# A change to a kernel

A Trainium2 kernel in raw Bass for eight cores. Each change is traced through the code before it is run; then its result is given, and at the end why.

## The inputs

From the reference program:

~~~python
D_MODEL = 1024
BATCH = 8
SEQ = 2048
DEPTH = 1
D_CONV = D_MODEL // 2
CONV_WIDTH = 3
N_HEADS = 8
N_KV_HEADS = 2
HEAD_DIM = 64
D_ATTN = N_HEADS * HEAD_DIM
IDX_HEADS = 8
IDX_DIM = 64
TOPK_MAX = 256
Q_BLOCK = 128
N_BRANCH = 2
D_FF = 4 * D_MODEL
LN_EPS = 1e-5
ALPHA = (2 * DEPTH) ** 0.25
BETA = (8 * DEPTH) ** -0.25
IN_SIZES = (D_CONV, D_CONV, D_CONV,
            N_HEADS * HEAD_DIM, N_KV_HEADS * HEAD_DIM, N_KV_HEADS * HEAD_DIM,
            IDX_HEADS * IDX_DIM, IDX_DIM, IDX_HEADS,
            N_BRANCH * D_MODEL)
D_IN = sum(IN_SIZES)
def setup_inputs(seed: int = 0) -> dict:
    key = jax.random.key(seed)
    ks = jax.random.split(key, 16)
    f32 = jnp.float32
    nrm = lambda k, shape, scale: jax.random.normal(k, shape, f32) * scale
    x = jax.random.normal(ks[0], (BATCH, SEQ, D_MODEL), f32)
    w_in = nrm(ks[1], (DEPTH, D_MODEL, D_IN), D_MODEL ** -0.5)
    conv_w = nrm(ks[2], (DEPTH, CONV_WIDTH, D_CONV), CONV_WIDTH ** -0.5)
    idx_k_norm_g = 1.0 + nrm(ks[3], (DEPTH, IDX_DIM), 0.02)
    idx_k_norm_b = nrm(ks[4], (DEPTH, IDX_DIM), 0.02)
    w_branch = nrm(ks[5], (DEPTH, N_BRANCH, D_CONV, D_MODEL), BETA * D_CONV ** -0.5)
    w_o = nrm(ks[6], (DEPTH, D_MODEL, D_MODEL), BETA * D_MODEL ** -0.5)
    ln1_g = 1.0 + nrm(ks[7], (DEPTH, D_MODEL), 0.02)
    ln1_b = nrm(ks[8], (DEPTH, D_MODEL), 0.02)
    w_up = nrm(ks[9], (DEPTH, D_MODEL, D_FF), BETA * D_MODEL ** -0.5)
    w_down = nrm(ks[10], (DEPTH, D_FF, D_MODEL), BETA * D_FF ** -0.5)
    ln2_g = 1.0 + nrm(ks[11], (DEPTH, D_MODEL), 0.02)
    ln2_b = nrm(ks[12], (DEPTH, D_MODEL), 0.02)
    return {"x": x, "w_in": w_in, "conv_w": conv_w,
            "idx_k_norm_g": idx_k_norm_g, "idx_k_norm_b": idx_k_norm_b,
            "w_branch": w_branch, "w_o": w_o, "ln1_g": ln1_g, "ln1_b": ln1_b,
            "w_up": w_up, "w_down": w_down, "ln2_g": ln2_g, "ln2_b": ln2_b}
~~~

## The kernel

This version passes the check below. Parts that the changes do not touch are left out, as marked.

~~~python
import numpy as np
import ml_dtypes
import concourse.bass as bass
import concourse.mybir as mybir
from concourse.bass_utils import run_bass_kernel_spmd
F32 = mybir.dt.float32
BF16 = mybir.dt.bfloat16
ALU = mybir.AluOpType
AF = mybir.ActivationFunctionType
AX = mybir.AxisListType
S = 2048
D = 1024
NT = S // 128
NCH = D // 128
DFF = 4096
NF = DFF // 128
ALPHA = 2.0 ** 0.25
LN_EPS = 1e-5
TOPK = 256
NIT = 10
NEG = -1.0e30
KEEP = 3.0e38
PAIRS = 7
RELUS = 4
C_B, C_C, C_U, C_Q, C_K, C_V, C_QI, C_KI, C_GA, C_GB = 0, 512, 1024, 1536, 2048, 2176, 2304, 2816, 2888, 3912
KB = 1024
class Signal:
    def __init__(self, nc, name, counts):
        self.title = name
        self.sem = nc.alloc_semaphore(name)
        self.count = 0
        self.known = name in counts
        self.counts = counts.setdefault(name, {})
    def on(self, event, by=1):
        self.count += by
        self.counts[event] = self.count
        return self.sem, by
    def name(self, event):
        self.counts[event] = self.count
    def at(self, event):
        if self.known and event not in self.counts and min([x for x in event if isinstance(x, int)], default=0) >= 0:
            raise KeyError((self.title, event))
        return self.sem, self.counts.get(event, 0)
    def all(self, events):
        return self.sem, max(self.at(e)[1] for e in events)
    def now(self):
        return self.sem, self.count
class Engine:
    def __init__(self, eng):
        self.eng = eng
        self.passed = {}
    def wait_ge(self, sem, count):
        if count > self.passed.get(sem.num, 0):
            self.passed[sem.num] = count
            self.eng.wait_ge(sem, count)
class Bank:
    def __init__(self, psum, number, before):
        self.f32 = psum[:, number * 512:(number + 1) * 512]
        self.bf16 = self.f32.bitcast(BF16)
        self.number = number
        self.before = before
        self.freed = []
    def free(self, signal, event):
        self.freed.append((signal.title, event))
class Banks:
    def __init__(self, nc, released, planned):
        self.psum = nc.alloc_psum_tensor("psum", [128, 4096], F32)
        self.planned = planned
        self.groups = {}
        self.latest = {}
        self.released = released
    def take(self, group):
        b = self.planned[group]
        before = self.latest.get(b)
        self.latest[b] = group
        self.groups[group] = Bank(self.psum, b, self.released.get(before, ()))
        return self.groups[group]
    def of(self, group):
        return self.groups[group]
    def both(self, group, n):
        b = self.groups[group].number
        return self.psum[:, b * 512:b * 512 + 1024].rearrange("p (g n) -> p g n", g=2)[:, :, 0:n]
RING = 4
GROUP = 1
def ix_cols(i, kc):
    return min(512, 128 * (i + 1) - kc * 512)
def at_cols(m, j):
    return 512 * (m + 1) - max(512 * m, 128 * j)
def n_kc(i):
    return (128 * (i + 1) + 511) // 512
IX = [(p, kc, hh) for p in range(1, PAIRS + 1) for kc in range(n_kc(2 * p)) for hh in range(4)]
IX_AT = {x: n for n, x in enumerate(IX)}
AT = [(m, hp, j) for m in range(4) for hp in range(4) for j in range(4 * m + 4)]
AT_AT = {x: n for n, x in enumerate(AT)}
def at_all(kind, ms):
    return [(kind, m, hp, j) for m in ms for hp in range(4) for j in range(0, 4 * m + 4, GROUP if kind == "pv" else 1)]
def ixa_all(m):
    return [("ixa", 2 * p + t, kc, hh) for p, kc, hh in IX for t in range(2) if p // 2 == m]
MERGE = [(dc, m) for m in range(4) for dc in range(NCH)]
GATE_AT = {(dc, m): 4 * dc + m for dc in range(NCH) for m in range(4)}
MERGE_AT = {x: n for n, x in enumerate(MERGE)}
def merge_all(kinds, ms=range(4), dcs=range(NCH)):
    return [(kind, dc, m) for kind in kinds for m in ms for dc in dcs]
def ym_all():
    return [("ym", m, hp) for m in range(4) for hp in range(4)]
def proj_all():
    return [(kind, j, 3) for kind in ("qi", "q") for j in range(4)] + [("ki", 3), ("kit", 3), ("k", 3), ("v", 3)]
PRE = [(name, i) for name, n in (("w_p", 4), ("w_o", 4), ("w_up", 16), ("w_dn", 16)) for i in range(n)]
def pre_all(name):
    return [("pre",) + x for x in PRE if x[0] == name]
def gates_all(ms=range(4), dcs=range(NCH)):
    return [(kind, dc, m) for kind in ("ga", "gb") for m in ms for dc in dcs]
def conv_all(ms=range(4)):
    return [(kind, j, m) for kind in ("cc", "cu", "cb") for j in range(4) for m in ms]
def masks_all():
    return [("mask", i) for i in range(2, NT)]
def wup_after(n):
    if n < 4:
        return gates_all([n]) + conv_all([n])
    return [("up", (n - 4) // 8, (n - 4) % 8 * 4 + x) for x in range(4)]
def wdn_after(q):
    if q < 3:
        return [("mk", i, j0) for i in (14, 15) for j0 in (0, 8)]
    if q < 6:
        return merge_all(["pp"])
    return [("wo", t) for t in range(NT)]
def slot(i, kc, hh):
    return (2 * IX_AT[i // 2, kc, hh] + i % 2) % RELUS
def ixb_before(i, kc, hh):
    return ("ixb",) + before(IX, IX_AT[i // 2, kc, hh], RELUS // 2)
def before(table, n, back):
    return table[n - back] if n >= back else (n - back,)
def pv_before(m, hp, j):
    x = before(AT, AT_AT[m, hp, j], RING)
    return ("pv",) + (x[:2] + (x[2] // GROUP * GROUP,) if len(x) > 1 else x)
def proj_units(m):
    units = [("ki", m)] + [("qi", j, m) for j in range(4)] + [("kn", m), ("kit", m)]
    return units + [("q", j, m) for j in range(4)] + [("k", m), ("v", m)]
def index_units(p):
    tiles = (2 * p, 2 * p + 1)
    units = [("dw", i) for i in tiles]
    for kc in range(n_kc(2 * p)):
        for kind in ("ixa", "rl"):
            units += [(kind, i, kc, hh) for hh in range(4) for i in tiles]
        units += [("ixb", p, kc, hh) for hh in range(4)] + [("ixe", i, kc) for i in tiles]
    return units + [("range", i) for i in tiles]
def bisect_units(p):
    units = []
    for it in range(NIT):
        units += [("bis", 2 * p, it), ("bis", 2 * p + 1, it)]
    for i in (2 * p, 2 * p + 1):
        units += [("mask", i)] + [("mk", i, j0) for j0 in range(0, i + 1, 8)]
    return units
def attention_units(m):
    units = []
    for hp in range(4):
        for j0 in range(0, 4 * m + 4, GROUP):
            units += [("sc", m, hp, j) for j in range(j0, j0 + GROUP)] + [("pv", m, hp, j0)]
        units += [("dn", m, hp), ("ym", m, hp)]
    return units
def conv_units():
    units = [("cw", 0), ("cw", 1)]
    for j in range(4):
        for m in range(4):
            units += [("cc", j, m), ("cu", j, m), ("cb", j, m)]
        if j < 2:
            units.append(("cw", j + 2))
    return units
def gate_units():
    units = [("gw", 0), ("gw", 1), ("gw", 2)]
    for dc in range(NCH):
        for m in range(4):
            units += [("ga", dc, m), ("gb", dc, m), ("gs", dc, m)]
        if dc + 3 < NCH:
            units.append(("gw", dc + 3))
    return units
def merge_units(m):
    units = []
    for dc in range(NCH):
        units += [("gl", dc, m), ("pp", dc, m)]
    return units
def norm_units(tiles):
    units = []
    for t in tiles:
        units += [("wo", t), ("ln", t), ("lh", t), ("nb", t), ("hT", t)]
        if t + 3 < NT:
            units.append(("xr", t + 3))
    return units
def all_units():
# ... lines 190 to 199 left out
    units += [("load", "w_p"), ("wdn", 0), ("wdn", 1), ("wdn", 2)] + [("wup", n) for n in range(4)]
    units += merge_units(0) + [("load", "w_o"), ("load", "lnp1"), ("xr", 0), ("xr", 1), ("xr", 2)]
    for m in range(1, 4):
        units += merge_units(m) + norm_units(range(4 * m - 4, 4 * m))
# ... lines 204 to 213 left out
class Part:
    def __init__(self, engine, unit, us, after, take, frees, lag, mb):
        self.engine, self.unit, self.us, self.after = engine, unit, us, after
        self.take, self.frees, self.lag, self.mb = take, frees, lag, mb
def mm(n):
    return n / 2400 + 0.005
def act_us(n):
    return 0.09 + n / 1200
def dve_us(n):
    return 0.08 + n / 960
def evict_us(n, packed=1):
    return act_us(n), 0.08 + n / (960 * packed)
def parts_of(u):
    kind = u[0]
    out = []
    def all_on(engine, units):
        return [(engine, x) for x in units]
    def part(engine, us, after=(), take=(), frees=(), lag=0.0, mb=0.0):
        out.append(Part(engine, u, us, [a for a in after if min([x for x in a[1] if isinstance(x, int)], default=0) >= 0], take, frees, lag, mb))
    if kind == "const":
        part("sp", 3.5, lag=6.0)
        part("dve", 4.0)
    elif kind == "xl":
        part("pool", 2.2 if u[1] == 0 else 0.9, lag=2.0, mb=1.0)
    elif u == ("load", "w_kw"):
        part("pool", 0.6, lag=2.0, mb=0.15)
    elif u == ("load", "w_qi"):
        part("pool", 2.2, lag=2.0, mb=1.0)
    elif kind == "ki":
        m = u[1]
# ... lines 244 to 259 left out
        after = [("pe", u)] + free
# ... lines 261 to 263 left out
    elif u == ("load", "w_q"):
        part("pool", 3.2, lag=2.0, mb=1.5)
    elif kind == "dw":
        i = u[1]
# ... lines 268 to 278 left out
        after = [("any", ("rl", i, kc, hh)) for i in tiles] + [("pool", ("dw", i)) for i in tiles]
# ... lines 280 to 284 left out
        after = [("pe", ("ixb", i // 2, kc, 3))]
# ... lines 286 to 294 left out
        after = [("pool", ("bis", i, it - 1)), ("dve", ("range", i))]
# ... lines 296 to 310 left out
        after = [("any", ("q", hp, m)), ("any", ("k", j // 4)), ("pe", pv_before(m, hp, j))]
# ... lines 312 to 315 left out
    elif kind == "pv":
        _, m, hp, j = u
        after = [("dve", ("sc", m, hp, x)) for x in range(j, j + GROUP)] + [("any", ("v", x // 4)) for x in range(j, j + GROUP)]
        if j > 0:
            after.append(("pe", ("pv", m, hp, j - GROUP)))
        part("pe", sum(2 * mm(at_cols(m, x)) + 0.02 for x in range(j, j + GROUP)), after, take=[("acc", m, hp, 0), ("acc", m, hp, 1)] if j == 0 else [])
    elif kind == "dn":
        _, m, hp = u
        n = 4 * m + hp
        part("dve", 1.85, [("pe", ("pv", m, hp, 4 * m + 4 - GROUP)), ("dve", ("ym", (n - 1) // 4, (n - 1) % 4))])
    elif kind == "ym":
        part("dve", 0.62, [("dve", ("dn",) + u[1:])], frees=[("acc",) + u[1:] + (g,) for g in range(2)])
    elif kind == "cw":
        j = u[1]
        part("pool", 1.0, all_on("pe", gates_all()) if j < 2 else [("pe", ("cb", j - 2, 3))], lag=2.0, mb=0.75)
    elif kind in ("cc", "cu", "cb"):
        j, m = u[1:]
        n = 4 * j + m
        last, back = ((n - 1) // 4, (n - 1) % 4), ((n - 2) // 4, (n - 2) % 4)
        part("pe", 8 * mm(512), [("pool", ("cw", j))] + ([("pe", ("cb",) + last), ("sp", ("gs", 7, 0)), ("sp", ("gs", 7, 1)), ("sp", ("gs", 7, 2)), ("sp", ("gs", 7, 3)), ("pe", ("ixb", 7, 3, 3))] + all_on("pe", ixa_all(2) + ixa_all(3)) if kind == "cc" else [("pe", ({"cu": "cc", "cb": "cu"}[kind], j, m))]), take=[u])
        if kind == "cc":
            part("any", evict_us(512), [("pe", u), ("act", ("cu",) + back), ("dve", ("cb",) + back), ("dve", ("cu",) + last)], frees=[u])
        elif kind == "cu":
            part("dve", 0.72, [("pe", u), ("any", ("cc", j, m)), ("dve", ("cu",) + last)], frees=[u])
            part("act", 0.72, [("dve", u), ("dve", ("cb",) + back)])
        elif kind == "cb":
            part("dve", 2.4, [("pe", u), ("act", ("cu", j, m))], frees=[u])
    elif kind == "pre":
        n = PRE.index(u[1:])
        part("pool", 1.0, [("pool", ("bis", 3 + 3 * n // 10, 3 * n % 10))], lag=2.0, mb=0.5)
    elif u == ("load", "w_p"):
        part("sp", 1.1, all_on("dve", masks_all()) + all_on("pool", pre_all("w_p")), lag=2.0, mb=1.0)
    elif u == ("load", "w_o"):
        part("sp", 0.2, all_on("dve", at_all("sc", [3])) + all_on("pool", pre_all("w_o")), lag=2.0, mb=1.0)
    elif u == ("load", "lnp1"):
        part("sp", 0.2, all_on("pe", at_all("pv", [3])), lag=2.0, mb=1.0)
    elif kind == "gw":
        dc = u[1]
        part("pool", 1.0, all_on("pe", gates_all(dcs=[dc - 3]) if dc > 2 else proj_all()), lag=2.0, mb=0.5)
    elif kind in ("ga", "gb"):
        dc, m = u[1:]
        n = GATE_AT[dc, m]
        part("pe", 8 * mm(512), [("pool", ("gw", dc)), ("pool", ("xl", m)), ("sp", ("gs", (n - 4) // 4, (n - 4) % 4))], take=[u])
        part("act", act_us(512), [("pe", u), ("sp", ("gs", (n - 4) // 4, (n - 4) % 4))], frees=[u])
    elif kind == "gs":
        part("sp", 0.55, [("act", ("ga",) + u[1:]), ("act", ("gb",) + u[1:])], lag=4.0, mb=0.28)
    elif kind == "gl":
        dc, m = u[1:]
        q = MERGE_AT[dc, m]
        after = [("sp", ("gs", dc, m)), ("pool", ("pp",) + before(MERGE, q, 4))]
        if q == 1:
            after += [("dve", ("cb", 3, 2)), ("dve", ("cb", 3, 3))]
        elif q == 2:
            after += all_on("dve", at_all("sc", [2]))
        elif q < 4:
            after.append(("pe", ("ixb", 7, 3, 3)))
        part("sp", 0.55, after, lag=2.0, mb=0.28)
    elif kind == "pp":
        dc, m = u[1:]
        n = MERGE_AT[dc, m]
        after = [("sp", ("load", "w_p")), ("pe", ("pp",) + before(MERGE, n, 1))] + [("dve", ("ym", m, hp)) for hp in range(4)] + [("dve", ("cb", j, m)) for j in range(4)]
        part("pe", 8 * mm(512), after, take=[u + (0,), u + (1,)])
        part("dve", 1.2, [("pe", u), ("sp", ("gl", dc, m))], frees=[u + (0,), u + (1,)])
        part("pool", 1.34, [("dve", u)] + (all_on("dve", at_all("sc", [2])) if m == 0 else [("dve", ("cb", 3, 2)), ("dve", ("cb", 3, 3))] if m < 3 else all_on("pe", at_all("sc", [3]))))
    elif kind == "xr":
        part("sp", 0.55, [("act", ("ln", u[1] - 3)), ("sp", ("load", "lnp1"))], lag=2.0, mb=0.5)
    elif kind == "wo":
        t = u[1]
        part("pe", 16 * mm(512), [("sp", ("load", "w_o"))] + [("pool", ("pp", dc, t // 4)) for dc in range(NCH)], take=[u + (0,), u + (1,)])
        part("dve", 2.8, [("pe", u), ("sp", ("xr", t)), ("act", ("ln", t - 2))], frees=[u + (0,), u + (1,)])
    elif kind == "ln":
        t = u[1]
        part("pool", 1.15, [("dve", ("wo", t))])
        part("dve", 0.28, [("pool", u)])
        part("act", 1.16, [("dve", u), ("sp", ("lh", t - 3)), ("act", ("nb", t - 3))] + all_on("dve", ym_all()))
    elif kind == "lh":
        part("dve", 1.3, [("act", ("ln", u[1])), ("sp", ("load", "lnp1"))])
        part("pool", 2.45, [("dve", u)])
        part("sp", 0.55, [("pool", u)], lag=2.0, mb=0.5)
    elif kind == "nb":
        part("act", 1.03, [("pool", ("lh", u[1])), ("pe", ("hT", u[1] - 2))] + all_on("pe", merge_all(["pp"], [0])))
    elif kind == "hT":
        part("pe", 0.5, [("act", ("nb", u[1]))], take=[u])
        part("any", evict_us(1024, 2), [("pe", u)], frees=[u])
    elif kind == "wup":
        n = u[1]
        part("sp", 0.55, all_on("pe", wup_after(n)) + all_on("pool", pre_all("w_up")), lag=2.0, mb=0.56)
    elif kind == "wdn":
        q = u[1]
        part("sp", 0.55, all_on("pe", wdn_after(q)) + (all_on("dve", masks_all()) if q < 3 else all_on("pool", merge_all(["pp"])) if q == 5 else []) + all_on("pool", pre_all("w_dn")), lag=2.0, mb=0.56)
    elif u == ("load", "lnp2"):
        part("sp", 0.2, all_on("pool", [("lh", t) for t in range(NT)]), lag=2.0, mb=1.0)
    elif kind == "up":
        _, g, f = u
        part("pe", 8 * mm(512), [("sp", ("wup", g * 8 + f // 4)), ("pe", ("down", g - 1, 2))] + [("any", ("hT", 4 * g + t)) for t in range(4)], take=[u])
        n = g * NF + f
        part("act", act_us(512), [("pe", u), ("dve", ("up", (n - 3) // NF, (n - 3) % NF))] + (all_on("pe", merge_all(["pp"])) if n < 3 else []), frees=[u])
        part("dve", 0.42, [("act", u)] + ([("pe", ("down", g - 1, t)) for t in range(4)] if g else all_on("pool", merge_all(["pp"]))))
    elif kind == "hr":
        t = u[1]
        part("sp", 0.55, [("act", ("l2", t - 3))] if t > 2 else [("sp", ("lh", t))] + all_on("act", [("ln", x) for x in range(NT)]), lag=2.0, mb=0.5)
    elif kind == "down":
        _, g, t = u
        part("pe", 64 * mm(512), all_on("dve", [("up", g, f) for f in range(NF)]) + all_on("sp", [("wdn", q) for q in range(8)]), take=[u + (0,), u + (1,)])
        part("dve", 2.8, [("pe", u), ("sp", ("hr", 4 * g + t)), ("act", ("l2", 4 * g + t - 2))], frees=[u + (0,), u + (1,)])
    elif kind == "l2":
        t = u[1]
        part("pool", 1.15, [("dve", ("down", t // 4, t % 4))])
        part("dve", 0.28, [("pool", u)])
        part("act", 1.16, [("dve", u)] + ([("sp", ("l3", t - 3))] if t > 2 else [("sp", ("lh", x)) for x in range(NT - 3, NT)] + [("act", ("nb", x)) for x in range(NT - 3, NT)]))
    elif kind == "l3":
        part("dve", 2.45, [("act", ("l2", u[1])), ("sp", ("load", "lnp2"))])
        part("sp", 0.55, [("dve", u)], lag=2.0, mb=0.5)
    else:
        raise ValueError(kind)
    return out
DMA_RATE = 0.18
SAME_SHAPE = 20
BANKS = {"sc": (0, 1, 2, 3), "ixl": (0, 1, 2, 3), "acc": (4, 5, 6, 7), "sacc": (4, 5, 6, 7)}
URGENT = ("bis", "mask", "mk", "range", "ixe", "dn", "ym", "dw")
EARLY = ("const", "xl", "x", "ki", "kn", "kit", "qi", "q", "k", "v", "ixa", "ixb", "sc", "pv", "cc", "cu", "cb", "mk")
def shape_of(unit):
    return {"sc": "quarters", "ixa": "quarters", "ixb": "quarters", "pv": "columns"}.get(unit[0], "whole")
class Plan:
    def __init__(self):
        units = all_units()
        rank, parts = {}, {}
        for n, u in enumerate(units):
            for x in parts_of(u):
                parts[x.engine, u] = x
# ... lines 446 to 465 left out
        while any(open_.values()):
            soonest, began = float("inf"), False
            for e in self.order:
# ... lines 469 to 501 left out
                end = now + us
                lag = x.lag
                if x.mb:
                    channel = max(channel, now) + x.mb / DMA_RATE
                    lag += max(channel - end, 0.0)
                for g in x.frees:
                    bank_free[self.bank[g]] = end + 0.2
# ... lines 509 to 512 left out
                for f in followers.get(best, ()):
                    wait = end + lag + (0.0 if e == "pe" and f[0] == "pe" else 0.28)
                    ready[f] = max(ready[f], wait)
                    left[f] -= 1
# ... lines 517 to 528 left out
    def choose(groups, bank_free, now):
        if groups and groups[0][0] in ("sc", "ixl"):
            pairs = [(b, b + 1) for b in (0, 2) if bank_free[b] <= now and bank_free[b + 1] <= now]
            return min(pairs, key=lambda x: max(bank_free[x[0]], bank_free[x[1]]), default=None)
        taken = []
        for g in groups:
            usable = [b for b in BANKS.get(g[0], range(8)) if bank_free[b] <= now and b not in taken]
            if not usable:
                return None
            taken.append(min(usable, key=lambda b: bank_free[b]))
        return taken
class Ctx:
    pass
def declare(nc, counts, released, plan):
# ... lines 543 to 545 left out
    def din(name, shape, dt=F32):
        return nc.dram_tensor(name, list(shape), dt, kind="ExternalInput").ap()
    k.x_d = din("x", [S, D])
    k.x_t_d = din("x_t", [4, 4, 128, 1024])
    k.w_kw_d = din("w_kw", [128, 576])
    k.w_qi_d = din("w_qi", [4, 128, 1024])
    k.w_q_d = din("w_q", [4, 128, 1024])
    k.w_k_d = din("w_k", [128, 1024])
    k.w_v_d = din("w_v", [128, 1024])
    k.w_cv_d = din("w_cv", [4, 128, 3072])
    k.w_g_d = din("w_g", [8, 128, 2048])
    k.convw_d = din("conv_w_t", [128, 12])
    k.ikg_d = din("ikg", [128, 64])
    k.ikb_d = din("ikb", [128, 64])
    k.w_br_d = din("w_branch", [2, 128, 4096])
    k.w_o_d = din("w_o", [2, 128, 4096])
    k.ln1g_d = din("ln1g", [128, D])
    k.ln1b_d = din("ln1b", [128, D])
    k.w_up_d = din("w_up", [8, 128, 4096])
    k.w_down_d = din("w_down", [8, 128, 4096])
    k.ln2g_d = din("ln2g", [128, D])
    k.ln2b_d = din("ln2b", [128, D])
    k.ident_d = din("ident", [128, 128], BF16)
    k.ident2_d = din("ident2", [128, 64], BF16)
    k.negtri_d = din("negtri", [128, 128])
    k.triT_d = din("triT", [128, 128], BF16)
    k.pow2_d = din("pow2", [128, 2 * NIT])
    k.out_d = nc.dram_tensor("out", [S, D], F32, kind="ExternalOutput").ap()
    k.pre = {name: nc.dram_tensor(name + "_b", [n, 128, 4096], BF16, kind="Internal").ap() for name, n in (("w_p", 2), ("w_o", 2), ("w_up", 8), ("w_dn", 8))}
    k.h_scr = nc.dram_tensor("h_scr", [S, D], F32, kind="Internal").ap()
    k.g_scr = nc.dram_tensor("g_scr", [32, 128, 1024], F32, kind="Internal").ap()
    base = (int(nc.sbuf_base) + 255) // 256 * 256
    nc.alloc_sbuf_tensor("slab", [128, int(nc.sbuf_usable_end) - base - 64], mybir.dt.uint8)
    def at(offset, name, shape, dt):
        t = nc.alloc_sbuf_tensor_at(name, [128] + list(shape), dt, offset=base + int(offset))
        return t[tuple(slice(None) for _ in range(len(shape) + 1))]
    k.ident = at(0, "ident", [128], BF16)
    k.ident2 = at(3840, "ident2", [64], BF16)
    k.triT = at(256, "triT", [128], BF16)
    k.negtri = at(512, "negtri", [128], F32)
    k.pow2 = at(1024, "pow2", [2 * NIT], F32)
    k.convw = at(1152, "convw", [12], F32)
    k.half = at(1216, "half", [4], F32)
    k.ikg = at(1280, "ikg", [64], F32)
    k.ikb = at(1536, "ikb", [64], F32)
    k.wi = at(1792, "wi", [NT, 8], F32)
    k.sm = [[at(2304 + 256 * (2 * i + e), "tk%d%d" % (i, e), [64], F32) for e in range(2)] for i in range(2)]
    k.st = [at(3328 + 128 * i, "st%d" % i, [24], F32) for i in range(2)]
    k.mv = [at(3584 + 64 * i, "mv%d" % i, [16], F32) for i in range(2)]
    k.rden = at(3712, "rden", [16], F32)
    k.kn = at(4 * KB, "kn", [4, 64], F32)
    k.kn2 = at(5 * KB, "kn2", [4, 128], BF16)
    k.xT = [at((6 + 8 * m) * KB, "xT%d" % m, [NCH, 512], BF16) for m in range(4)]
    k.kiT2 = at(38 * KB, "kiT2", [S], BF16)
    k.qiT = [at((42 + 4 * i) * KB, "qiT%d" % i, [4, 512], BF16) for i in range(2)]
    k.qT = [at(o * KB, "qT%d" % m, [4, 512], BF16) for m, o in enumerate((50, 54, 82, 50))]
    k.kT = at(58 * KB, "kT", [S], BF16)
    k.V = at(62 * KB, "V", [NT, 128], BF16)
    k.ones = at(66 * KB, "ones", [64], BF16)
    k.y_bT = [at((70 + 4 * m) * KB, "y_bT%d" % m, [4, 512], BF16) for m in range(4)]
    k.maskT = [at((86 + 12 * i) * KB, "maskT%d" % i, [12 + 4 * i, 512], BF16) for i in range(2)]
    k.score = [at((114 + 8 * i) * KB, "score%d" % i, [S], F32) for i in range(4)]
    k.junk = [at((146 + 4 * e) * KB, "junk%d" % e, [S], BF16) for e in range(2)]
    k.rtmp = at(154 * KB, "rtmp", [RELUS, 2, 512], BF16)
    k.dw = [at((162 + i) * KB, "dw%d" % i, [8, 64], BF16) for i in range(2)]
    k.ptile = at(166 * KB, "ptile", [RING, 2, 512], BF16)
    k.dturn = at(182 * KB, "dturn", [512], F32)
    k.rcb = at(184 * KB, "rcb", [512], F32)
    k.w_qi = [at((186 + 2 * j) * KB, "w_qi%d" % j, [NCH, 128], BF16) for j in range(4)]
    k.w_q = [at((194 + 2 * j) * KB, "w_q%d" % j, [NCH, 128], BF16) for j in range(4)]
    k.w_k = at(202 * KB, "w_k", [NCH, 128], BF16)
    k.w_v = at(204 * KB, "w_v", [NCH, 128], BF16)
    k.w_kw = at(206 * KB, "w_kw", [NCH, 72], BF16)
    k.w_cv = [at((186 + 6 * i) * KB, "w_cv%d" % i, [3, NCH, 128], BF16) for i in range(2)]
    k.vpad = [at(198 * KB + 2080 * i, "vpad%d" % i, [514], F32) for i in range(2)]
    k.cacc = [at(198 * KB + 4160 + 2048 * i, "cacc%d" % i, [512], F32) for i in range(2)]
    k.w_gs = [at((186 + 4 * i) * KB, "w_gs%d" % i, [2, NCH, 128], BF16) for i in range(3)]
    k.sgs = [at(o * KB, "sgs%d" % i, [2, 512], F32) for i, o in enumerate((198, 202, 174, 178))]
    k.w_p = [at((114 + 8 * s) * KB, "w_p%d" % s, [2, 4, 512], BF16) for s in range(2)]
    k.y_aT = [at(o * KB, "y_aT%d" % m, [4, 512], BF16) for m, o in enumerate((38, 42, 46, 154))]
    k.sgr = [at(o * KB, "sgr%d" % i, [2, 512], F32) for i, o in enumerate((162, 202, 94, 158))]
    k.mT = [at(o * KB, "mT%d" % m, [NCH, 512], BF16) for m, o in enumerate((86, 186, 194, 50))]
    k.w_o = [at((98 + 8 * half) * KB, "w_o%d" % half, [NCH, 512], BF16) for half in range(2)]
    k.lng = at(58 * KB, "lng", [D], F32)
    k.lnb = at(62 * KB, "lnb", [D], F32)
    k.xr = [at(o * KB, "xr%d" % i, [D], F32) for i, o in enumerate((66, 166, 170))]
    k.nn = [at((174 + 4 * i) * KB, "nn%d" % i, [D], F32) for i in range(3)]
    k.nbt = [at((70 + 2 * i) * KB, "nbt%d" % i, [D], BF16) for i in range(2)]
    k.hT = k.mT
    k.wup = [at(o * KB, "wup%d" % i, [NCH, 512], BF16) for i, o in enumerate((6, 14, 22, 30))]
    k.w_dn = [at(o * KB, "w_dn%d" % i, [4, D], BF16) for i, o in enumerate((130, 138, 146, 114, 122, 154, 98, 106))]
    k.upT = [at(o * KB + 1024 * i, "upT%d_%d" % (o, i), [512], BF16) for o, n in ((74, 12), (38, 4), (46, 4), (94, 4), (162, 4), (202, 4)) for i in range(n)]
    k.rt = [at((42 + i) * KB, "rt%d" % i, [512], BF16) for i in range(3)]
    k.ps = Banks(nc, released, plan.bank)
    k.signals = {}
    def signal(name):
        k.signals[name] = Signal(nc, name, counts)
        return k.signals[name]
    k.pe_done = signal("pe_done")
    k.act_done = signal("act_done")
    k.dve_done = signal("dve_done")
    k.pool_done = signal("pool_done")
    k.const_in = signal("const_in")
    k.x_in = [[signal("x_in%d%d" % (m, i)) for i in range(4)] for m in range(4)]
    k.qi_in = [signal("qi_in%d" % j) for j in range(4)]
    k.q_in = [signal("q_in%d" % j) for j in range(4)]
    k.p_in = signal("p_in")
    k.w_in_s = {n: signal("in_" + n) for n in ("w_kw", "w_k", "w_v", "w_o", "lnp1", "lnp2")}
    k.pre_in = {name: signal("pre_" + name) for name in k.pre}
    k.cv_in = [signal("cv_in%d" % i) for i in range(2)]
    k.w_dn_in = [signal("w_dn_in%d" % i) for i in range(8)]
    k.wup_in = [signal("wup_in%d" % i) for i in range(4)]
    k.gs_out = [signal("gs_out%d" % i) for i in range(4)]
    k.gl_in = [signal("gl_in%d" % i) for i in range(4)]
    k.gw_in = [signal("gw_in%d" % i) for i in range(3)]
    k.xr_in = [signal("xr_in%d" % i) for i in range(3)]
    k.h_out = [signal("h_out%d" % i) for i in range(3)]
    k.hr_in = [signal("hr_in%d" % i) for i in range(3)]
    k.o_out = [signal("o_out%d" % i) for i in range(3)]
    def by(unit):
        return k.dve_done if plan.who.get(unit) == "dve" else k.act_done
    k.by = by
    return k
def pe_program(k, units):
    nc, ps, by = k.nc, k.ps, k.by
    pe = Engine(nc.tensor)
    done, act, dve, pool = k.pe_done, k.act_done, k.dve_done, k.pool_done
    def bank(group):
        b = ps.take(group)
        for signal, event in b.before:
            pe.wait_ge(*k.signals[signal].at(event))
        return b
    def project(group, p, w, x, n=NCH):
        for c in range(n):
            i = nc.tensor.matmul(p, w(c), x[:, c, :], start=(c == 0), stop=(c == n - 1))
        i.then_inc(*done.on(group))
    for u in units:
# ... lines 683 to 772 left out
        elif kind == "pv":
            _, m, hp, j0 = u
            if j0 == 0:
                for s in range(2):
                    bank(("acc", m, hp, s))
            pe.wait_ge(*dve.at(("ones",)))
            for j in range(j0, j0 + GROUP):
                n = at_cols(m, j)
                pe.wait_ge(*by(("v", j // 4)).at(("v", j // 4)))
                pe.wait_ge(*dve.at(("sc", m, hp, j)))
                for s in range(2):
                    for g in range(2):
                        i = nc.tensor.matmul(ps.of(("acc", m, hp, s)).f32[64 * g:64 * g + 64, 512 - n:512], k.ones if s else k.V[:, j, 64 * g:64 * g + 64],
                                             k.ptile[:, AT_AT[m, hp, j] % RING, g, 0:n], start=(j == 0), stop=(j == 4 * m + 3))
            i.then_inc(*done.on(u))
        elif kind in ("cc", "cu", "cb"):
# ... lines 789 to 801 left out
        elif kind == "pp":
            dc, m = u[1:]
            for s, y in enumerate((k.y_aT[m], k.y_bT[m])):
                b = bank(u + (s,))
                pe.wait_ge(*k.p_in.at("in"))
# ... lines 807 to 850 left out
def act_program(k, units):
# ... lines 852 to 854 left out
    for u in units:
# ... lines 856 to 912 left out
        elif kind == "sc":
# ... lines 914 to 917 left out
            act.wait_ge(*pe.at(pv_before(m, hp, j)))
            nc.scalar.activation(out=k.ptile[:, a % RING, :, 0:n], in_=ps.both(u + (0,), n), func=AF.Exp, scale=0.125).then_inc(*done.on(("exp", m, hp, j)))
            for g in range(2):
                ps.of(u + (g,)).free(done, ("exp", m, hp, j))
        elif kind == "cc":
# ... lines 923 to 927 left out
            for i in range(4):
                act.wait_ge(*k.gs_out[i].at(("out", 28 + i)))
            nc.scalar.copy(out=k.vpad[n % 2][:, 2:514], in_=ps.of(u).f32).then_inc(*done.on(u))
            ps.of(u).free(done, u)
# ... lines 932 to 937 left out
        elif kind in ("ga", "gb"):
# ... lines 939 to 941 left out
            act.wait_ge(*pe.at(u))
            act.wait_ge(*k.gs_out[n % 4].at(("out", n - 4)))
            act.wait_ge(*pe.all(proj_all()))
            nc.scalar.activation(out=k.sgs[n % 4][:, s, :], in_=ps.of(u).f32, func=AF.Tanh, scale=0.5).then_inc(*done.on(u))
            ps.of(u).free(done, u)
        elif kind == "ln":
            t = u[1]
            mv = k.mv[t % 2]
# ... lines 950 to 985 left out
def dve_program(k, units):
# ... lines 987 to 989 left out
    def stats(r, st, mv, name, t, before):
        for q in range(2):
            v.wait_ge(*done.at(("res" + name, t, q)))
            nc.vector.bn_stats(out=st[:, q * 6:(q + 1) * 6], in_=r[:, q * 512:(q + 1) * 512]).then_inc(*done.on(("st" + name, t)))
        v.wait_ge(*done.now())
        v.wait_ge(*act.at(before))
        nc.vector.bn_aggr(out=mv[:, 0:2], in_=st[:, 0:12]).then_inc(*done.on(("var" + name, t)))
    def scaled_mean(mv, name, t):
        v.wait_ge(*pool.at(("rstd" + name, t)))
        nc.vector.scalar_tensor_tensor(out=mv[:, 4:5], in0=mv[:, 0:1], scalar=-1.0, in1=mv[:, 2:3], op0=ALU.mult,
                                       op1=ALU.mult).then_inc(*done.on(("nmr" + name, t)))
    def residual(t, name, alpha, banks, loaded):
        r = k.xr[t % 3]
        for half in range(2):
            b = ps.of(banks + (half,))
            v.wait_ge(*pe.at(banks + (half,)))
            v.wait_ge(*loaded)
            nc.vector.scalar_tensor_tensor(out=r[:, half * 512:(half + 1) * 512], in0=r[:, half * 512:(half + 1) * 512], scalar=alpha,
                                           in1=b.f32, op0=ALU.mult, op1=ALU.add).then_inc(*done.on(("res" + name, t, half)))
            b.free(done, ("res" + name, t, half))
    for u in units:
        kind = u[0]
        if kind == "const":
            nc.vector.memset(k.ones, 1.0).then_inc(*done.on(("ones",)))
            nc.vector.memset(k.half, -0.5).then_inc(*done.on(("half",)))
            v.wait_ge(*k.const_in.at("all"))
# ... lines 1016 to 1144 left out
        elif kind == "sc":
            _, m, hp, j = u
            n = at_cols(m, j)
            pt = k.ptile[:, AT_AT[m, hp, j] % RING, :, 0:n]
            v.wait_ge(*done.at(("mask0",)))
            for i_ in range(max(2, 4 * m), 4 * m + 4):
# ... lines 1151 to 1163 left out
        elif kind == "dn":
            _, m, hp = u
            n = 4 * m + hp
            v.wait_ge(*pe.at(("pv", m, hp, 4 * m + 4 - GROUP)))
            v.wait_ge(*done.at(("ym", (n - 1) // 4, (n - 1) % 4)))
            nc.vector.transpose(out=k.dturn, in_=ps.of(("acc", m, hp, 1)).f32).then_inc(*done.on(("turn", m, hp)))
# ... lines 1170 to 1179 left out
        elif kind == "cc":
# ... lines 1181 to 1186 left out
            for i in range(4):
                v.wait_ge(*k.gs_out[i].at(("out", 28 + i)))
            nc.vector.tensor_copy(out=k.vpad[n % 2][:, 2:514], in_=ps.of(u).f32).then_inc(*done.on(u))
            ps.of(u).free(done, u)
# ... lines 1191 to 1228 left out
        elif kind == "wo":
            t = u[1]
            residual(t, "1", 2.0 * ALPHA, u, k.xr_in[t % 3].at(("in", t)))
            stats(k.xr[t % 3], k.st[t % 2], k.mv[t % 2], "1", t, ("ln", t - 2))
        elif kind == "ln":
            scaled_mean(k.mv[u[1] % 2], "1", u[1])
        elif kind == "lh":
            t = u[1]
            v.wait_ge(*act.at(("ln", t)))
            v.wait_ge(*k.w_in_s["lnp1"].at("in"))
            nc.vector.tensor_tensor(out=k.nn[t % 3], in0=k.nn[t % 3], in1=k.lng, op=ALU.mult).then_inc(*done.on(u))
        elif kind == "hT":
# ... lines 1241 to 1268 left out
def pool_program(k, units):
# ... lines 1270 to 1272 left out
    def load(dst, src, signal, event="in"):
        nc.gpsimd.dma_start(out=dst, in_=src).then_inc(*signal.on(event, 16))
    def rstd(mean_var, var_out, out, eps, event):
        nc.gpsimd.tensor_scalar(out=var_out, in0=mean_var, scalar1=eps, scalar2=None, op0=ALU.add).then_inc(*done.on(event))
        p.wait_ge(*done.now())
        p.wait_ge(*dve.at(("half",)))
        nc.gpsimd.tensor_tensor(out=out, in0=var_out, in1=k.half[:, 0:out.shape[-1]], op=ALU.pow).then_inc(*done.on(event))
    for u in units:
# ... lines 1281 to 1344 left out
        elif kind == "pp":
# ... lines 1346 to 1355 left out
            nc.gpsimd.tensor_tensor(out=k.mT[m][:, dc, :], in0=k.sgr[q % 4][:, 0, :], in1=k.sgr[q % 4][:, 1, :], op=ALU.add).then_inc(*done.on(u))
        elif kind in ("ln", "l2"):
            t = u[1]
            name, eps = ("1", 4.0 * LN_EPS) if kind == "ln" else ("2", LN_EPS)
            mv = k.mv[t % 2]
            p.wait_ge(*dve.at(("var" + name, t)))
            rstd(mv[:, 1:2], mv[:, 3:4], mv[:, 2:3], eps, ("rstd" + name, t))
        elif kind == "lh":
            t = u[1]
            p.wait_ge(*dve.at(u))
            p.wait_ge(*k.w_in_s["lnp1"].at("in"))
            nc.gpsimd.tensor_tensor(out=k.nn[t % 3], in0=k.nn[t % 3], in1=k.lnb, op=ALU.add).then_inc(*done.on(u))
def sp_program(k, units):
    nc, by = k.nc, k.by
    sp = Engine(nc.sync)
    pe, act, dve, pool = k.pe_done, k.act_done, k.dve_done, k.pool_done
    def load(dst, src, signal, event="in"):
        nc.sync.dma_start(out=dst, in_=src).then_inc(*signal.on(event, 16))
    for u in units:
        kind = u[0]
        if kind == "const":
            for dst, src in ((k.ident, k.ident_d), (k.ident2, k.ident2_d), (k.ikg, k.ikg_d), (k.ikb, k.ikb_d), (k.triT, k.triT_d), (k.negtri, k.negtri_d), (k.pow2, k.pow2_d), (k.convw, k.convw_d)):
                nc.sync.dma_start(out=dst, in_=src).then_inc(*k.const_in.on("all", 16))
        elif kind == "gs":
            dc, m = u[1:]
            n = GATE_AT[dc, m]
            sp.wait_ge(*act.at(("ga", dc, m)))
            sp.wait_ge(*act.at(("gb", dc, m)))
            nc.sync.dma_start(out=k.g_scr[n].rearrange("p (s n) -> p s n", s=2), in_=k.sgs[n % 4]).then_inc(*k.gs_out[n % 4].on(("out", n), 16))
        elif kind == "gl":
            dc, m = u[1:]
            n, q = GATE_AT[dc, m], MERGE_AT[dc, m]
            sp.wait_ge(*k.gs_out[n % 4].at(("out", n)))
            sp.wait_ge(*pool.at(("pp",) + before(MERGE, q, 4)))
            if q == 1:
                sp.wait_ge(*dve.all([("cb", 3, 2), ("cb", 3, 3)]))
            elif q == 2:
                sp.wait_ge(*dve.all(at_all("sc", [2])))
            elif q < 4:
                sp.wait_ge(*pe.at(("ixb", 7, 3, 3)))
            nc.sync.dma_start(out=k.sgr[q % 4], in_=k.g_scr[n].rearrange("p (s n) -> p s n", s=2)).then_inc(*k.gl_in[q % 4].on(("in", q), 16))
        elif u == ("load", "w_p"):
            sp.wait_ge(*dve.all(masks_all()))
            sp.wait_ge(*k.pre_in["w_p"].all(pre_all("w_p")))
            for s in range(2):
                load(k.w_p[s], k.pre["w_p"][s].rearrange("p (h c n) -> p h c n", h=2, c=4), k.p_in)
        elif u == ("load", "w_o"):
            sp.wait_ge(*dve.all(at_all("sc", [3])))
            sp.wait_ge(*k.pre_in["w_o"].all(pre_all("w_o")))
            for half in range(2):
                load(k.w_o[half], k.pre["w_o"][half].rearrange("p (c n) -> p c n", c=NCH), k.w_in_s["w_o"])
        elif kind == "wup":
            n = u[1]
            sp.wait_ge(*pe.all(wup_after(n)))
            sp.wait_ge(*k.pre_in["w_up"].all(pre_all("w_up")))
            load(k.wup[n % 4], k.pre["w_up"][n % 8].rearrange("p (c n) -> p c n", c=NCH), k.wup_in[n % 4], ("in", n))
        elif kind == "wdn":
            q = u[1]
            sp.wait_ge(*pe.all(wdn_after(q)))
            if q < 3:
                sp.wait_ge(*dve.all(masks_all()))
            elif q == 5:
                sp.wait_ge(*pool.all(merge_all(["pp"])))
            sp.wait_ge(*k.pre_in["w_dn"].all(pre_all("w_dn")))
            load(k.w_dn[q], k.pre["w_dn"][q].rearrange("p (f n) -> p f n", f=4), k.w_dn_in[q])
        elif u == ("load", "lnp1"):
            sp.wait_ge(*pe.all(at_all("pv", [3])))
            for dst, src in ((k.lng, k.ln1g_d), (k.lnb, k.ln1b_d)):
                nc.sync.dma_start(out=dst, in_=src).then_inc(*k.w_in_s["lnp1"].on("in", 16))
        elif kind == "xr":
            t = u[1]
            sp.wait_ge(*act.at(("ln", t - 3)))
            sp.wait_ge(*pe.all(at_all("pv", [3])))
            nc.sync.dma_start(out=k.xr[t % 3], in_=k.x_d[t * 128:(t + 1) * 128, :]).then_inc(*k.xr_in[t % 3].on(("in", t), 16))
        elif kind == "lh":
            t = u[1]
            sp.wait_ge(*pool.at(u))
            nc.sync.dma_start(out=k.h_scr[t * 128:(t + 1) * 128, :], in_=k.nn[t % 3]).then_inc(*k.h_out[t % 3].on(("out", t), 16))
        elif u == ("load", "lnp2"):
            sp.wait_ge(*pool.all([("lh", t) for t in range(NT)]))
            for dst, src in ((k.lng, k.ln2g_d), (k.lnb, k.ln2b_d)):
                nc.sync.dma_start(out=dst, in_=src).then_inc(*k.w_in_s["lnp2"].on("in", 16))
        elif kind == "hr":
            t = u[1]
            if t > 2:
                sp.wait_ge(*act.at(("l2", t - 3)))
            else:
                sp.wait_ge(*act.all([("ln", x) for x in range(NT)]))
            sp.wait_ge(*k.h_out[t % 3].at(("out", t)))
            nc.sync.dma_start(out=k.xr[t % 3], in_=k.h_scr[t * 128:(t + 1) * 128, :]).then_inc(*k.hr_in[t % 3].on(("in", t), 16))
        elif kind == "l3":
            t = u[1]
            sp.wait_ge(*dve.at(("ob", t)))
            nc.sync.dma_start(out=k.out_d[t * 128:(t + 1) * 128, :], in_=k.nn[t % 3]).then_inc(*k.o_out[t % 3].on(("out", t), 16))
    for i in range(3):
        sp.wait_ge(*k.o_out[i].at(("out", NT - 3 + (i - (NT - 3)) % 3)))
def walk(counts, released, plan):
    nc = bass.Bass("TRN2", target_bir_lowering=False)
    k = declare(nc, counts, released, plan)
    pe_program(k, plan.order["pe"])
    act_program(k, plan.order["act"])
    dve_program(k, plan.order["dve"])
    pool_program(k, plan.order["pool"])
    sp_program(k, plan.order["sp"])
    released.update({g: tuple(b.freed) for g, b in k.ps.groups.items()})
    return nc
def build_program():
    counts, released, plan = {}, {}, Plan()
    walk(counts, released, plan)
    return walk(counts, released, plan)
def _host_consts():
    ident = np.eye(128, dtype=np.float32).astype(ml_dtypes.bfloat16)
    tri = np.triu(np.ones((128, 128), dtype=np.float32)).T
    negtri = np.where(tri > 0, 0.0, NEG).astype(np.float32)
    k = np.arange(NIT)
    p2 = np.concatenate([2.0 ** -(k + 2.0), 2.0 * 2.0 ** -(k + 2.0)]).astype(np.float32)
    pow2 = np.ascontiguousarray(np.broadcast_to(p2[None, :], (128, 2 * NIT))).astype(np.float32)
    tri_t = np.where(tri.T > 0, KEEP, 0.0).astype(ml_dtypes.bfloat16)
    return ident, negtri, tri_t, pow2
def _bcast(v, n=128):
    v = np.asarray(v, dtype=np.float32).reshape(1, -1)
    return np.ascontiguousarray(np.broadcast_to(v, (n, v.shape[1])))
def _tiles(w):
    rows, cols = w.shape
    return np.ascontiguousarray(w.reshape(rows // 128, 128, cols).transpose(1, 0, 2).reshape(128, -1))
def make_in_maps(inputs, cores):
    ident, negtri, tri_t, pow2 = _host_consts()
    cw = np.asarray(inputs["conv_w"], dtype=np.float32)[0]
    conv_w_t = np.ascontiguousarray(cw.reshape(3, 4, 128).transpose(2, 1, 0).reshape(128, 12))
    w_in = np.asarray(inputs["w_in"][0], dtype=np.float32)
# ... lines 1486 to 1491 left out
    shared = {
# ... lines 1493 to 1510 left out
        "ident": ident, "ident2": np.tile(ident[:64, :64], (2, 1)), "negtri": negtri, "triT": tri_t, "pow2": pow2,
# ... lines 1512 to 1520 left out
def kernel(**inputs):
    nc = build_program()
    in_maps = make_in_maps(inputs, list(range(8)))
    res = run_bass_kernel_spmd(nc, in_maps, core_ids=list(range(8)))
    out = np.stack([np.asarray(r["out"], dtype=np.float32) for r in res.results], axis=0)
    return out
~~~

## The check

Each version is built for the chip and then run in the instruction-level simulator with its race detector on. The run must end, and the outputs must be finite and agree with the reference within bounds. A version can fail by a data race, a semaphore race, a deadlock, NaN or inf, wrong values, a read of memory that it has not written, or a refusal by the build. The simulator fills memory that was never written with NaN and refuses most reads of bytes that still belong to an earlier tile. The race detector takes semaphore waits and drains, with what follows from them, as order. Queue order serves between TensorE's matmuls and transposes, except in the row-tile case below; on another engine it does not order a compute instruction's write after an earlier compute instruction's read, whatever the distance. It also counts as data races, when nothing orders them, two engines on one PSUM bank and 32-partition quadrant, reads included; two matmuls from different row tiles of one tiling mode into one bank and quadrant; and two Pool instructions in which different Q7 cores both read or both write the same 16 partitions, the cores being counted from each operand's start partition. A wait on an engine's compute instruction covers its earlier compute instructions. Most reads of SBUF or PSUM bytes last written under another tensor's name are refused, padding included.

## Change 1, to the kernel above

~~~diff
--- before.py
+++ after.py
@@ -80,8 +80,8 @@
     def both(self, group, n):
         b = self.groups[group].number
         return self.psum[:, b * 512:b * 512 + 1024].rearrange("p (g n) -> p g n", g=2)[:, :, 0:n]
-RING = 4
-GROUP = 1
+RING = 6
+GROUP = 2
 def ix_cols(i, kc):
     return min(512, 128 * (i + 1) - kc * 512)
 def at_cols(m, j):
@@ -378,7 +378,7 @@
         part("dve", 1.2, [("pe", u), ("sp", ("gl", dc, m))], frees=[u + (0,), u + (1,)])
         part("pool", 1.34, [("dve", u)] + (all_on("dve", at_all("sc", [2])) if m == 0 else [("dve", ("cb", 3, 2)), ("dve", ("cb", 3, 3))] if m < 3 else all_on("pe", at_all("sc", [3]))))
     elif kind == "xr":
-        part("sp", 0.55, [("act", ("ln", u[1] - 3)), ("sp", ("load", "lnp1"))], lag=2.0, mb=0.5)
+        part("sp", 0.55, [("act", ("ln", u[1] - 3)), ("sp", ("load", "lnp1")), ("sp", ("gs", 7, 3))], lag=2.0, mb=0.5)
     elif kind == "wo":
         t = u[1]
         part("pe", 16 * mm(512), [("sp", ("load", "w_o"))] + [("pool", ("pp", dc, t // 4)) for dc in range(NCH)], take=[u + (0,), u + (1,)])
@@ -601,14 +601,14 @@
     k.qT = [at(o * KB, "qT%d" % m, [4, 512], BF16) for m, o in enumerate((50, 54, 82, 50))]
     k.kT = at(58 * KB, "kT", [S], BF16)
     k.V = at(62 * KB, "V", [NT, 128], BF16)
-    k.ones = at(66 * KB, "ones", [64], BF16)
+    k.ones = at(3968, "ones", [64], BF16)
     k.y_bT = [at((70 + 4 * m) * KB, "y_bT%d" % m, [4, 512], BF16) for m in range(4)]
     k.maskT = [at((86 + 12 * i) * KB, "maskT%d" % i, [12 + 4 * i, 512], BF16) for i in range(2)]
     k.score = [at((114 + 8 * i) * KB, "score%d" % i, [S], F32) for i in range(4)]
     k.junk = [at((146 + 4 * e) * KB, "junk%d" % e, [S], BF16) for e in range(2)]
     k.rtmp = at(154 * KB, "rtmp", [RELUS, 2, 512], BF16)
     k.dw = [at((162 + i) * KB, "dw%d" % i, [8, 64], BF16) for i in range(2)]
-    k.ptile = at(166 * KB, "ptile", [RING, 2, 512], BF16)
+    k.ptile = at(164 * KB, "ptile", [RING, 2, 512], BF16)
     k.dturn = at(182 * KB, "dturn", [512], F32)
     k.rcb = at(184 * KB, "rcb", [512], F32)
     k.w_qi = [at((186 + 2 * j) * KB, "w_qi%d" % j, [NCH, 128], BF16) for j in range(4)]
@@ -620,7 +620,7 @@
     k.vpad = [at(198 * KB + 2080 * i, "vpad%d" % i, [514], F32) for i in range(2)]
     k.cacc = [at(198 * KB + 4160 + 2048 * i, "cacc%d" % i, [512], F32) for i in range(2)]
     k.w_gs = [at((186 + 4 * i) * KB, "w_gs%d" % i, [2, NCH, 128], BF16) for i in range(3)]
-    k.sgs = [at(o * KB, "sgs%d" % i, [2, 512], F32) for i, o in enumerate((198, 202, 174, 178))]
+    k.sgs = [at(o * KB, "sgs%d" % i, [2, 512], F32) for i, o in enumerate((198, 202, 176, 66))]
     k.w_p = [at((114 + 8 * s) * KB, "w_p%d" % s, [2, 4, 512], BF16) for s in range(2)]
     k.y_aT = [at(o * KB, "y_aT%d" % m, [4, 512], BF16) for m, o in enumerate((38, 42, 46, 154))]
     k.sgr = [at(o * KB, "sgr%d" % i, [2, 512], F32) for i, o in enumerate((162, 202, 94, 158))]
@@ -1426,6 +1426,7 @@
             t = u[1]
             sp.wait_ge(*act.at(("ln", t - 3)))
             sp.wait_ge(*pe.all(at_all("pv", [3])))
+            sp.wait_ge(*k.gs_out[3].at(("out", 31)))
             nc.sync.dma_start(out=k.xr[t % 3], in_=k.x_d[t * 128:(t + 1) * 128, :]).then_inc(*k.xr_in[t % 3].on(("in", t), 16))
         elif kind == "lh":
             t = u[1]
~~~

### Trace

1. The hunks in order.
   - `RING` 4→6 and `GROUP` 1→2: these set the ptile slot count, the size of a pv unit, and the indices in `pv_before`, `at_all`, `attention_units` and `dn`.
   - `parts_of("xr")`: one more planner edge, from `("gs", 7, 3)`.
   - `k.ones`: 66 KB → byte 3968.
   - `k.ptile`: 166 KB → 164 KB, now six slots.
   - `k.sgs`: third buffer 174→176 KB, fourth 178→66 KB.
   - `sp_program("xr")`: an added wait on `gs_out[3]` for `("out", 31)`.

2. Grouping. Every (m, hp) has 4m+4 key tiles, an even count: 4, 8, 12 and 16. `range(0, 4*m+4, 2)` therefore gives whole pairs. The AT indices start at 0, 16, 48 and 96 for m = 0 to 3, and there are 160 in all. The pv event is named by the even j0, and `done.on(u)` fires once, after the matmuls of both tiles. `pv_before` maps `x[2]` to `x[2] // 2 * 2`, `dn` asks for `4m+2`, and `at_all("pv", ...)` steps by 2. Every event asked for exists.

3. Could the ring deadlock? The exp at index a waits for the pv holding a-6. For a = 6 (m=1 does not start until 16, so this is m=0, hp=1, j=2), that is index 0: `("pv",0,0,0)`. For a = 7, index 1 belongs to the same event. For a = 159, index 153 is (3, 3, 9), which maps to j0 = 8. The awaited pv is three groups back, and a group needs only its own two scores. The two scores of a group can hold the bank pairs (0,1) and (2,3), and each exp frees its own pair before the pv. No cycle arises here.

4. pv reads. The loop waits on `("sc", m, hp, j)` and V for each j in the group, and it uses `AT_AT[m, hp, j] % RING` for the slot. DVE computes its slot with the same expression, and so does ACT with `a % RING`. The accumulator starts at j = 0 and stops at `4*m + 3`, which is the last odd j. This closes.

5. `ones` holds 64 bf16, so 128 bytes: 3968 to 4096. `ident2` is 3840 to 3968, `rden` is 3712 to 3776, and `kn` begins at 4096. There is no overlap. The memset writes it under the same name, and pv waits on `("ones",)`.

6. `sgs[3]` at 66 to 70 KB. V is 62 to 66 KB and `y_bT0` begins at 70 KB. The one later tenant printed at that range is `xr[0]`, also 66 to 70 KB. Its load now waits on `gs_out[3]` for event 31. The n values on that signal are 3, 7, ..., 31, so its last increment is the one awaited, and the DMA's read of `sgs[3]` is over when that full count arrives. The planner carries the matching edge.

7. `sgs[2]` at 176 to 180 KB. ptile now ends at 164 + 6·2 = 176 KB, so they touch without overlapping. Later tenants are `nn[0]` (174 to 178) and `nn[1]` (178 to 182). Both are written in `ln`, which needs `wo`, hence `pp`, hence conv, and the `cc` evictions wait on every `gs_out[i]` at `28 + i`. `nn[0]` also covers ptile slot 5 (174 to 176). The planner gives `ln` on ACT all of `ym_all()`, which follows every pv. The matching emitted lines in `act_program` are left out.

8. Low end of ptile. Slot 0 is now 164 to 166 KB, slot 1 is 166 to 168, and so on. `xr[1]` (166) and `xr[2]` (170) wait on `at_all("pv", [3])`, which covers slots 1 to 4. `dw` is 162 to 164 KB and clear. `k.sgr[0]` is at 162 KB with shape `[2, 512]` F32: 4096 bytes, 162 to 166 KB. Its second half, `[:, 1, :]`, is exactly the bytes of ptile slot 0. Does anything hold the first load into `sgr[0]` until attention has finished with slot 0?

9. The load is `gl` with q = 0, (dc, m) = (0, 0). Its waits are `gs_out[0]` at `("out", 0)`; `("pp",) + before(MERGE, 0, 4)`, which is `("pp", -4)` and hence count 0; and, through `elif q < 4`, `pe.at(("ixb", 7, 3, 3))`. That last wait covers PE work up to the final index matmul. It protected `dw`, the former neighbour in that range.

10. Where slot 0's last users lie. For m = 3 the indices 96, 102, ..., 156 fall in slot 0. Index 96 is (3, 0, 0) and index 156 is (3, 3, 12), each with 512 columns. DVE's `sc` for m = 3 waits on masks 12 to 15. Masks 14 and 15 come from the bisection of pair 7, which starts after `("ixb", 7, 3, 3)`. So every pv of m = 3, and the DVE masking before it, comes after the event that `gl` 0 awaits. That wait cannot cover them.

11. Could an earlier SP instruction supply the order? `load w_p` waits on the masks and on `pre_in`. `wup` 0 to 3 wait on gates and conv matmuls. `wdn` 0 to 2 wait on `mk`. The waits that do reach m = 3 attention sit on `load w_o` (`at_all("sc", [3])`), `lnp1` and `xr`, which come after `merge_units(0)` in the printed unit list. The planner's `gl` entry for q = 0 has no edge to pv either. It becomes ready once the last ixb is done, so its order gives no reason to place it behind those units.

12. The reverse order is missing too. The printed exp waits before writing slot 0 include `pv_before`, and nothing printed there refers to `gl_in` or `pp`. Some `act_program` lines of `sc` are left out. An order with the exps all after the pp reads would have attention m = 3 wait for the merge, and no planner edge shows that. Later loads into `sgr[0]`, such as q = 4, wait only on pp 0, whose y inputs are `ym` of m = 0.

13. Does the DMA queue help? The Trainium skill's DMA page gives the completion semaphore as the ordering an author has, so a load on SP is ordered against ACT, DVE and PE only through waits. The DMA's write into 164 to 166 KB and the exp, mask and pv accesses of slot 0 have no such chain. In the old layout the ring began at 166 KB, just past `sgr[0]`.

14. Forecast. Grouping, `ones`, `sgs[3]` and `sgs[2]` hold up on the printed lines. The move of ptile onto the upper half of `sgr[0]` leaves the first `gl` load unordered with attention m = 3 on slot 0. It should be reported as a data race between the SP load and the ptile accesses. A refused read of bytes under another name, or damaged gates and probabilities, would be second to that, since the unordered write comes first.

Verdict before the run: it fails with a data race (chance of passing: 4 in 100).

### Result

The version failed with a data race.

~~~text
RaceCondition: Single-core race (core 0)
WRITE(ptile_93) without proper synchronization with prior op WRITE(sgr0_126) that updates gl_in0 to 16, but this WRITE only waited on gl_in0 >= 0. The prior op is SDMA packets on HWDGE queue of SP (qSPDynamicHW) engines 0,1,2,3,4,5,6,7,8,9,10,11,12,13,14,15 (#37 on engine 0).
Prior Instruction I-13656 :  SP DMACopy out=[dt.float32@sgr0_126_set:[[1024, 128], [1, 1024]]] in=[dt.float32@g_scr_set:[[1024, 128], [1, 1024]]] queue=qSPDynamicHW mode=Copy oob_is_err=True cce_op=AluOpType.bypass single_packet=False ant_dge_precooked=True  update:S[gl_in0]+=16
Current Instruction I-8904 : ACT Activation out=[dt.bfloat16@ptile_93_set:[[6144, 128], [1, 1024]]] in=[dt.float32@psum_set:[[4096, 128], [1, 1024]], 0, 0.125, 0] func=ActivationFunctionType.Exp  update:S[act_done]++1
~~~

## Trying a fix

Steps 8 to 13 found it: I-13656 is the SP load that raises gl_in0 to 16, and I-8904 is the ACT Exp writing ptile with gl_in0 >= 0. The buffers must be disjoint: ptile returns to 166 KB, and sgs[2] moves to 178 KB, above six slots.

~~~diff
--- before.py
+++ after.py
@@ -609,5 +609,5 @@
     k.rtmp = at(154 * KB, "rtmp", [RELUS, 2, 512], BF16)
     k.dw = [at((162 + i) * KB, "dw%d" % i, [8, 64], BF16) for i in range(2)]
-    k.ptile = at(164 * KB, "ptile", [RING, 2, 512], BF16)
+    k.ptile = at(166 * KB, "ptile", [RING, 2, 512], BF16)
     k.dturn = at(182 * KB, "dturn", [512], F32)
     k.rcb = at(184 * KB, "rcb", [512], F32)
@@ -621,5 +621,5 @@
     k.cacc = [at(198 * KB + 4160 + 2048 * i, "cacc%d" % i, [512], F32) for i in range(2)]
     k.w_gs = [at((186 + 4 * i) * KB, "w_gs%d" % i, [2, NCH, 128], BF16) for i in range(3)]
-    k.sgs = [at(o * KB, "sgs%d" % i, [2, 512], F32) for i, o in enumerate((198, 202, 176, 66))]
+    k.sgs = [at(o * KB, "sgs%d" % i, [2, 512], F32) for i, o in enumerate((198, 202, 178, 66))]
     k.w_p = [at((114 + 8 * s) * KB, "w_p%d" % s, [2, 4, 512], BF16) for s in range(2)]
     k.y_aT = [at(o * KB, "y_aT%d" % m, [4, 512], BF16) for m, o in enumerate((38, 42, 46, 154))]
~~~

The bytes now run sgr[0] 162 to 166 KB, ptile 166 to 178, sgs[2] 178 to 182, dturn from 182, without overlap. Slots 4 and 5 meet only nn[0], whose chain passes through an xr load that waits on pv of m = 3. sgs[2] meets nn[1], behind the gs_out waits of cc. No wait or planner edge changes. The remaining risk is a fault of the grouping in left-out lines that the first race hid. Chance of passing: 90 in 100.

The patched version passed the check.

The pass confirms that the two moves cure the race: the load and the exp share no bytes, and no order is added. The grouping, the six slots, `ones` and `sgs[3]` stay, so nothing is given up. "The buffers must be disjoint" is too strong: a wait of `gl` 0 on the m = 3 pv events was another way, untried. The forecast's risk in left-out lines did not show; the patched version was not run on a chip.

## Why change 1 failed

The deciding rule comes from the check: only semaphore waits and drains, with what follows from them, order an SP load against an ACT write. Before the change no such order was needed there, because the ring and `sgr[0]` were disjoint.

A chip would be exposed too. The Trainium skill's DMA page leaves an author only semaphores for ordering, so gate values could replace probabilities, or the reverse (not run).

The trace in hindsight. The forecast was right. Steps 8 to 12 decided it.

One clause is too narrow: step 12 says that later loads into `sgr[0]`, such as q = 4, wait only on pp 0, but the printed `gl` branch makes q = 4 wait on `gs_out[0]` for `("out", 16)` as well. The finding about the first load does not rest on it. Recounted: 16+32+48+64 = 160 indices; slot 0 at 96 and 156; ring end 164 + 12 = 176 KB; `ones` 3968 to 4096; all agree.

Step 7 on `nn[0]` and step 12 on the exp rested partly on left-out lines of `act_program`. The message settles step 12: no wait of the exp covered the load. The patched version keeps the grouping, `ones` and `sgs[3]` unchanged, and its ring reaches further under `nn[0]`, to 178 KB; it passed, so those doubts close for the checker.

To carry over. When a buffer at a fixed offset is moved or grown in either direction, compute the byte range of every buffer it now overlaps, and check that waits put the last reads and writes of one before the first accesses of the other on the shared bytes. Waits written for an earlier tenant of those bytes need not cover the new one.
